# A change to a kernel

A Trainium2 kernel in raw Bass. Each change is traced through the code before it is run; then its result is given, and at the end why.

## The inputs

From the reference program:

~~~python
D_MODEL = 1024
BATCH = 1
SEQ = 2048
DEPTH = 1
CHUNK = 64
Q_BLOCK = 128
N_MEM = 256
EPS = 1e-6
ROPE_THETA = 500000.0
SB_HEADS = 8
SB_HEAD_DIM = D_MODEL // 16
SB_WIDTH = SB_HEADS * SB_HEAD_DIM
DF_HEADS = 4
DF_QK_DIM = D_MODEL // 32
DF_V_DIM = 2 * DF_QK_DIM
DF_WIDTH = DF_HEADS * DF_V_DIM
DF_ROT_DIMS = DF_QK_DIM // 4
MEM_HEADS = 4
MEM_HEAD_DIM = D_MODEL // 16
MEM_WIDTH = MEM_HEADS * MEM_HEAD_DIM
MIX_WIDTH = SB_WIDTH + DF_WIDTH + MEM_WIDTH
PROJ_SIZES = (SB_WIDTH, SB_WIDTH, SB_WIDTH, SB_WIDTH,
              2 * DF_HEADS * DF_QK_DIM, 2 * DF_HEADS * DF_QK_DIM,
              DF_WIDTH, DF_WIDTH,
              MEM_WIDTH, MEM_WIDTH)
PROJ_WIDTH = sum(PROJ_SIZES)
kernel_name = 'hymba_stickbreak_diffattn_memxattn_block'
_drawn_inputs = setup_inputs
def setup_inputs(seed: int = 0) -> dict:
    key = jax.random.key(seed)
    ks = jax.random.split(key, 12)
    f32 = jnp.float32
    x = jax.random.normal(ks[0], (BATCH, SEQ, D_MODEL), f32)
    mem = jax.random.normal(ks[1], (BATCH, N_MEM, D_MODEL), f32)
    offset = jax.random.randint(ks[2], (BATCH, 1), 0, 4096, dtype=jnp.int32)
    positions = (offset + jnp.arange(SEQ, dtype=jnp.int32)[None, :]).astype(jnp.int32)
    w_in = jax.random.normal(ks[3], (DEPTH, D_MODEL, PROJ_WIDTH), f32) * D_MODEL ** -0.5
    w_mem_kv = jax.random.normal(ks[4], (DEPTH, D_MODEL, 2 * MEM_WIDTH), f32) * D_MODEL ** -0.5
    w_out = jax.random.normal(ks[5], (DEPTH, MIX_WIDTH, D_MODEL), f32) * MIX_WIDTH ** -0.5
    g_pre = 1.0 + 0.02 * jax.random.normal(ks[6], (DEPTH, D_MODEL), f32)
    g_post = 1.0 + 0.02 * jax.random.normal(ks[7], (DEPTH, D_MODEL), f32)
    g_mem = 1.0 + 0.02 * jax.random.normal(ks[8], (DEPTH, D_MODEL), f32)
    g_subln = 1.0 + 0.02 * jax.random.normal(ks[9], (DEPTH, DF_V_DIM), f32)
    df_lambda = 0.1 * jax.random.normal(ks[10], (DEPTH, 4, DF_QK_DIM), f32)
    return {'x': x, 'mem': mem, 'positions': positions, 'w_in': w_in, 'w_mem_kv': w_mem_kv,
            'w_out': w_out, 'g_pre': g_pre, 'g_post': g_post, 'g_mem': g_mem,
            'g_subln': g_subln, 'df_lambda': df_lambda}
def setup_inputs(seed=0):
    import zlib
    import numpy as np
    out = dict(_drawn_inputs(seed))
    spreads = {}
    factors = {'g_post': 4.056, 'g_mem': 8.0, 'g_subln': 5.688, 'df_lambda': 4.744}
    for name, (base, spread) in spreads.items():
        noise = np.random.default_rng([zlib.crc32(name.encode()), seed]).standard_normal(out[name].shape)
        drawn = base * np.exp(spread * noise) if base else spread * noise
        out[name] = __import__('jax').numpy.asarray(drawn.astype(out[name].dtype))
    for name, factor in factors.items():
        out[name] = (out[name] * factor).astype(out[name].dtype)
    return out
~~~

## The kernel

This version passes the check below. Parts that the changes do not touch are left out, as marked.

~~~python
from contextlib import ExitStack
import math
import numpy as np
import concourse.bass as bass
from concourse import mybir
F32 = mybir.dt.float32
F32R = mybir.dt.float32r
BF16 = mybir.dt.bfloat16
I32 = mybir.dt.int32
ACT = mybir.ActivationFunctionType
ALU = mybir.AluOpType
AXX = mybir.AxisListType.X
P = 128
D = 1024
S = 2048
DC = D // P
SB = S // P
TQ = 512
NT = S // TQ
NMEM = 256
EPS = 1e-6
HD = 64
SB_H, DF_H, M_H = 8, 4, 4
DQ = 32
V_W = (SB_H + DF_H) * HD
WIDE, NARROW = 256, 128
N_V, N_G = V_W // WIDE, D // WIDE
C_SB = N_V + N_G
C_MK = C_SB + SB_H
C_X = C_MK + 4
# ... lines 31 to 34 left out
SB_STEPS = [(t, kb, max(0, kb - 4 * t)) for t in range(NT) for kb in range(4 * t + 4)]
N_ST = len(SB_STEPS)
SB_LAST = {t: max(i for i, s in enumerate(SB_STEPS) if s[0] == t) for t in range(NT)}
Z_BANK = (0, 1, 2, 3, 6)
SB_LEAD = 5
# ... lines 40 to 53 stand in the diff
GROUPS = (4, 4, 3, 3, 3)
GROUP_AT = tuple(sum(GROUPS[:g]) for g in range(len(GROUPS)))
N_GR = len(GROUPS)
PAIR = (SB + 1) * P
# ... lines 58 to 70 left out
def evacs(G, on_act):
    return sum((g % N_GR in EVAC_ACT) == on_act for g in range(G))
OUT_ROWS = [row for k in range(SB // 2) for row in (SB - 1 - k, k)]
WO_SLOT = {5 + 3 * k: k for k in range(DC)}
def build(nc, x, mem, positions, w_wide, w_narrow, w_out, g_pre, g_post, g_mem, g_subln,
          df_lambda, const_sq, const_col, out):
    ctx = ExitStack()
    with ctx:
        def sb(name, shape, dt, stack=ctx):
            return stack.enter_context(nc.sbuf_tensor(name, shape, dt))
        def sem(name):
            return ctx.enter_context(nc.semaphore(name))
# ... lines 83 to 87 left out
        rot_scr = dram("rot_scr", (2, P, S))
        qk_scr = dram("qk_scr", (DF_H, 2, P, S))
        ident = sb("ident", [P, P], F32)
        negtri = sb("negtri", [P, P], F32R)
        rotperm = sb("rotperm", [P, P], F32)
# ... lines 93 to 98 left out
        qk_scale = sb("qk_scale", [P, 1], F32)
        w_raw = sb("w_raw", [P, DC * WIDE], F32)
# ... lines 101 to 107 left out
        with ExitStack() as a:
            ring_r = sb("ring_r", [P, 6, TQ], F32R, a)
        ring = sb("ring", [P, 6, TQ], F32)
        v1 = sb("v1", [P, SB, HD + 1], F32)
        acc = sb("acc", [P, 2, 4, HD], F32)
        ps = ctx.enter_context(nc.psum_tensor("ps", [P, 8, 512], F32))
        with ExitStack() as first:
# ... lines 115 to 126 left out
            with ExitStack() as a:
                sb_s = sb("sb_s", [P, S], F32R, a)
                sb_ma = sb("sb_ma", [P, S], F32R, a)
                sb_mb = sb("sb_mb", [P, S], F32R, a)
                sp_hi = sb("sp_hi", [P, 4, TQ], F32R, a)
            with ExitStack() as a:
# ... lines 133 to 138 stand in the diff
                with ExitStack() as b:
                    qm_hi = sb("qm_hi", [P, S], F32R, b)
                    qm_lo = sb("qm_lo", [P, S], F32R, b)
        with ExitStack() as last:
            wo_hi = sb("wo_hi", [P, DC, D], F32R, last)
            wo_lo = sb("wo_lo", [P, DC, D], F32R, last)
            with ExitStack() as a:
                df_qk = [[sb(f"df_{n}{u}", [P, 2, S], F32R, a) for n in ("q", "k")] for u in range(2)]
                df_q, df_k = ([df_qk[u][n] for u in range(2)] for n in range(2))
# ... lines 148 to 156 left out
        mem_x, mem_h, mem_g = (ring[:, 2 * i:2 * i + 2, :].rearrange("p a b -> p (a b)") for i in range(3))
# ... lines 158 to 163 left out
        def raw(cols, dc):
            return w_raw[:, dc * cols:(dc + 1) * cols]
        spare = w_hl[:, 2 * DC * NARROW:].rearrange("p (a u n) -> p a u n", a=2, u=2)
        hi_tmp, lo_tmp = spare[:, 0], spare[:, 1]
        X_SUM, X_SRC = 4, 5
        psf = ps[:].rearrange("p b n -> p (b n)")
        def m_col(k, i):
            return small[:, 8 + 8 * k + 2 * (i % 4):10 + 8 * k + 2 * (i % 4)]
        def df_ps(j):
            return psf[:, (j % 3) * KEYS:(j % 3 + 1) * KEYS]
        def df_stat(s, k, n=1):
            return small[:, 128 + 20 * (s % 3) + k:128 + 20 * (s % 3) + k + n]
        def df_rc(b):
# ... lines 177 to 184 stand in the diff
            return small[:, 8 + 8 * k + 4 * u:8 + 8 * k + 4 * u + n]
        const_in, const_ok = sem("const_in"), sem("const_ok")
        x_in = [sem(f"x_in{u}") for u in range(4)]
        x_sq, x_var, x_ln, x_y0, x_nr, h_rows = (sem(n) for n in ("x_sq", "x_var", "x_ln", "x_y0", "x_nr", "h_rows"))
        ht_ps, ht_hi_ok, ht_lo_ok = sem("ht_ps"), sem("ht_hi_ok"), sem("ht_lo_ok")
        w_raw_in, w_hi_ok, w_lo_ok, w_free = sem("w_raw_in"), sem("w_hi_ok"), sem("w_lo_ok"), sem("w_free")
        vg_ps, vg_ok, vg_e, vg_ch = sem("vg_ps"), sem("vg_ok"), sem("vg_e"), sem("vg_ch")
        vg_out = [sem("vg_out0"), sem("vg_out1")]
        pos_in, trig_ch, trig_val, trig_out = sem("pos_in"), sem("trig_ch"), sem("trig_val"), sem("trig_out")
        sp_ps, sp_act, sp_dve = sem("sp_ps"), sem("sp_act"), sem("sp_dve")
        sb_z, sb_e, sb_ln, sb_sp, sb_hi, sb_lo, sb_cum, sb_w, sb_o, sb_acc, sb_ch = (
            sem("sb_" + n) for n in ("z", "e", "ln", "sp", "hi", "lo", "cum", "w", "o", "acc", "ch"))
        sb_zero = sem("sb_zero")
        sb_v, sb_yout = [sem("sb_v0"), sem("sb_v1")], [sem("sb_yout0"), sem("sb_yout1")]
        mm_in, mm_sq, mm_ch, mm_ln, mm_y0, mm_h, mm_ps, mm_hi, mm_lo, mm_kv, mm_ka, mm_kd = (
            sem("mm_" + n) for n in ("in", "sq", "ch", "ln", "y0", "h", "ps", "hi", "lo", "kv", "ka", "kd"))
        x_pj, m_qhi, m_qlo = sem("x_pj"), sem("m_qhi"), sem("m_qlo")
# ... lines 202 to 209 stand in the diff
        df_z, df_mn, df_b, df_e, df_st, df_kap = (sem("df_" + n) for n in ("z", "mn", "b", "e", "st", "kap"))
        df_p2s, df_a, df_t, df_at_a, df_at_d, df_o = (
            sem("df_" + n) for n in ("p2s", "a", "t", "at_a", "at_d", "o"))
        df_oc, df_ot, df_ob, df_sq, df_ss, df_f, df_var, df_ln, df_y0, df_nr, df_r, df_g, df_yok = (
            sem("df_" + n) for n in ("oc", "ot", "ob", "sq", "ss", "f", "var", "ln", "y0", "nr", "r", "g", "yok"))
        df_pad = [sem("df_pad0"), sem("df_pad1")]
        pool_go = sem("pool_go")
        lam_ch, lam_e = sem("lam_ch"), sem("lam_e")
        wo_in, wo_hi_ok, wo_lo_ok, gpost_in = [sem("wo_in0"), sem("wo_in1")], sem("wo_hi_ok"), sem("wo_lo_ok"), sem("gpost_in")
        o_xr, o_out = ([sem(f"o_{n}{u}") for u in range(2)] for n in ("xr", "out"))
        o_in = [sem(f"o_in{u}") for u in range(4)]
        o_yg, o_tps, o_thi, o_tlo, o_ps, o_sq, o_ch, o_var, o_ln, o_y0, o_nr, o_n, o_fin = (
            sem("o_" + n) for n in ("yg", "tps", "thi", "tlo", "ps", "sq", "ch", "var", "ln", "y0", "nr", "n", "fin"))
# ... lines 223 to 225 left out
        w_raw_n = w_raw[:, 0:DC * NARROW]
        @block.sync
        def _(sp):
# ... lines 229 to 234 left out
            sp.dma_start(lam_in, df_lambda.broadcast_to((P, 4 * DQ))).then_inc(const_in, 16)
# ... lines 236 to 247 left out
            sp.dma_start(w_raw[:], w_wide[0]).then_inc(w_raw_in, 16)
            load_x(3)
            for i in range(1, SB + 7):
                if i + 3 < SB:
                    load_x(i + 3)
                if i == 6:
                    sp.wait_ge(w_lo_ok, DC)
                    sp.dma_start(w_raw[:], w_wide[1]).then_inc(w_raw_in, 16)
# ... lines 256 to 262 left out
            for c in range(1, N_V):
                sp.wait_ge(w_lo_ok, c * DC + DC)
                sp.dma_start(w_raw[:], w_wide[c + 1]).then_inc(w_raw_in, 16)
                for b in range(8):
                    store_v(c, b)
            def store_gates(c):
                for b in range(8):
                    sp.wait_ge(vg_ok, c * 8 + (N_V * 8 + 8 + b + 1))
                    for r in range(2):
                        s = (2 * b + r) * P
                        sp.dma_start(gate_scr[s:s + P, bass.ts(c, WIDE)],
                                     ring[:, b % 2, r * WIDE:(r + 1) * WIDE]).then_inc(vg_out[b % 2], 16)
            with sp.Fori(0, N_G - 1) as c:
                sp.wait_ge(w_lo_ok, c * DC + (N_V + 1) * DC)
                sp.dma_start(w_raw[:], w_wide[c + (N_V + 1)]).then_inc(w_raw_in, 16)
# ... lines 278 to 281 left out
            sp.dma_start(rot_scr[0], turns[:]).then_inc(trig_out, 16)
            sp.dma_start(rot_scr[1], trig[:]).then_inc(trig_out, 16)
# ... lines 284 to 289 left out
            def stick(h, more):
                sp.wait_ge(w_lo_ok, h * DC + (C_SB + 1) * DC)
                sp.dma_start(w_raw_n, w_narrow[h + 1]).then_inc(w_raw_in, 16)
                for t in range(NT):
                    if t == NT - 1 and more:
                        sp.wait_ge(sb_o, h * N_ST + (1 + SB_STEPS.index((NT - 1, 4, 0))))
# ... lines 296 to 307 left out
            sp.dma_start(mem_x, mem[0:P, :]).then_inc(mm_in, 16)
            sp.wait_ge(mm_h, 1)
            sp.dma_start(mem_x, mem[P:2 * P, :]).then_inc(mm_in, 16)
            for c in range(C_MK, C_X + 1):
# ... lines 312 to 323 stand in the diff
                sp.wait_ge(df_hi, f + 1)
                sp.dma_start(qk_scr[h, 0, :, cols], hi_tmp[:, f % 2, :].bitcast(F32)).then_inc(qk_out[f % 2], 16)
                sp.wait_ge(df_lo, f + 1)
                sp.dma_start(qk_scr[h, 1, :, cols], lo_tmp[:, f % 2, :].bitcast(F32)).then_inc(qk_out[f % 2], 16)
            def load_qk(h):
                u, half = h % 2, S // 2
                for part, dst, row, first in ((0, df_k, 2 * DQ, 0), (0, df_q, 0, half), (1, df_k, 2 * DQ, half), (2, df_q, 0, 0)):
                    cols = slice(first, first + half)
                    for r, hl in enumerate((0, 1, 0) if dst is df_k else (0, 0, 1)):
                        sp.dma_start(dst[u][r * DQ:(r + 1) * DQ, :, cols].bitcast(F32),
                                     qk_scr[h, hl, row:row + 2 * DQ, cols].rearrange("(m p) s -> p m s", m=2)
                                     ).then_inc(df_in[u][part], 16)
# ... lines 336 to 342 stand in the diff
                    sp.wait_ge(w_lo_ok, (C_X + k) * DC)
                    sp.dma_start(w_raw_n, w_narrow[C_X + k - C_SB]).then_inc(w_raw_in, 16)
                i = slot - 3
                if 0 <= i < N_MT:
                    sp.wait_ge(m_y, i + 1)
                    c0, qb = (SB_H + DF_H + 2 * (i // SB)) * HD, i % SB
                    sp.dma_start(y_scr[qb * P:(qb + 1) * P, c0:c0 + 2 * HD].rearrange("p (a d) -> p a d", a=2),
                                 acc[:, i % 2, 0:2, :]).then_inc(m_yout[i % 2], 16)
# ... lines 351 to 365 stand in the diff
                if k >= 2:
                    sp.wait_ge(wo_lo_ok, k - 1)
                sp.dma_start(w_raw[:, (k % 2) * D:(k % 2 + 1) * D], w_out[k * P:(k + 1) * P, :]).then_inc(wo_in[k % 2], 16)
            def load_y(i):
                row, first = OUT_ROWS[i], (DF_H - 1) * SB // 4
                if i == 0:
                    for q in range(2):
                        sp.wait_ge(sb_yout[q], 1 + 16 * SB_H * NT // 2)
                        sp.wait_ge(m_yout[q], 16 * N_MT // 2)
# ... lines 375 to 427 left out
        def _(pe):
# ... lines 429 to 437 left out
            def first_chunk(t):
# ... lines 439 to 442 left out
                dst = ps[:, 4 + b % 4, r * WIDE:(r + 1) * WIDE]
# ... lines 444 to 459 left out
            with pe.Fori(1, N_V + N_G) as c:
                for b in range(8):
                    pe.wait_ge(vg_ok, c * 8 + (b + 1))
                    for r in range(2):
                        s = (2 * b + r) * P
                        dst = ps[:, b, r * WIDE:(r + 1) * WIDE]
# ... lines 466 to 474 left out
            def project(c, n, bank, done, part=None):
                for dc in range(DC) if part is None else range(2 * part, 2 * part + 2):
                    if n == 0:
                        pe.wait_ge(w_lo_ok, c * DC + (dc + 1))
                    cols = slice(n * TQ, (n + 1) * TQ)
                    pe.matmul(ps[:, bank, :], w_hi(NARROW, dc), ht_hi[:, dc, cols], start=(dc == 0), stop=False)
                    pe.matmul(ps[:, bank, :], w_hi(NARROW, dc), ht_lo[:, dc, cols], start=False, stop=False)
                    mm = pe.matmul(ps[:, bank, :], w_lo(NARROW, dc), ht_hi[:, dc, cols], start=False, stop=(dc == DC - 1))
                    if n == NT - 1 and dc < DC - 1:
                        mm.then_inc(w_free, 1)
                if part in (None, 3):
                    mm.then_inc(done, 1)
# ... lines 487 to 550 left out
            for b in range(2):
                pe.wait_ge(mm_h, b + 1)
                for dc in range(DC):
                    if dc % 4 == 0 and b == 1:
                        pe.wait_ge(mm_lo, dc // 4 + 1)
                    mm = pe.transpose(ps[:, dc // 4, (dc % 4) * P:(dc % 4 + 1) * P], mem_h[:, dc * P:(dc + 1) * P], ident[:])
                mm.then_inc(mm_ps, 1)
            pe.wait_ge(mm_lo, 4)
            for k in range(4):
                if k >= 2:
                    pe.wait_ge(mm_ka, k - 1)
                    pe.wait_ge(mm_kd, 2)
                for dc in range(DC):
                    pe.wait_ge(w_lo_ok, (C_MK + k) * DC + dc + 1)
                    for b in range(2 if k >= 2 else 1):
                        first, end = dc == 0, dc == DC - 1
                        if k < 2:
                            dst, rows = ps[:, 2 + k, 0:NMEM], slice(0, NMEM)
                            pe.matmul(dst, w_hi(NARROW, dc), mt_hi[:, dc, rows], start=first, stop=False)
                            pe.matmul(dst, w_hi(NARROW, dc), mt_lo[:, dc, rows], start=False, stop=False)
                            mm = pe.matmul(dst, w_lo(NARROW, dc), mt_hi[:, dc, rows], start=False, stop=end)
                        else:
                            dst, rows = ps[:, 2 * k + b, 0:P], slice(b * P, (b + 1) * P)
                            pe.matmul(dst, mt_hi[:, dc, rows], w_hi(NARROW, dc), start=first, stop=False)
                            pe.matmul(dst, mt_hi[:, dc, rows], w_lo(NARROW, dc), start=False, stop=False)
                            mm = pe.matmul(dst, mt_lo[:, dc, rows], w_hi(NARROW, dc), start=False, stop=end)
                    if dc < DC - 1:
# ... lines 578 to 594 stand in the diff
            for i in range(N_MT + 2):
                if i < N_MT:
                    p, qb = i // SB, i % SB
                    if qb % 4 == 0:
                        pe.wait_ge(m_qlo, i // 4 + 1)
# ... lines 600 to 606 stand in the diff
                    mm.then_inc(m_s, 1)
                if 1 <= i <= N_MT:
                    k = i - 1
                    pe.wait_ge(m_pt, max(0, k - 1))
                    pe.wait_ge(m_p, k + 1)
                    for ab in range(4):
                        mm = pe.transpose(ps[:, 4 + k % 2, ab * P:(ab + 1) * P], ring[:, k % 2, ab * P:(ab + 1) * P], ident[:])
                    mm.then_inc(m_t, 1)
                if i >= 2:
                    k = i - 2
                    p = k // SB
                    pe.wait_ge(m_y, k)
                    pe.wait_ge(m_pt, k + 1)
                    for a in range(2):
                        for b in range(2):
                            mm = pe.matmul(ps[:, 6, a * HD:(a + 1) * HD],
                                           ring[:, 2 + k % 2, (2 * a + b) * P:(2 * a + b + 1) * P],
                                           vm[:, b, (2 * p + a) * HD:(2 * p + a + 1) * HD], start=(b == 0), stop=(b == 1))
                    mm.then_inc(m_o, 1)
                for e in X_AT[i - 1]:
                    if e in X_D:
                        x_exchange(X_D.index(e))
                for e in X_AT[i]:
                    x_project(e)
            def df_scores(s, j):
                if s >= N_SL:
                    return
# ... lines 634 to 639 stand in the diff
                    part = (0, 1, 4).index(j)
                    pe.wait_ge(df_in[u][part], (96, 48, 48)[part] * (s // 16 + 1))
                if U >= 3:
                    pe.wait_ge(df_e, U - 2)
                for g in range(-(-keys // TQ)):
                    w = min(TQ, keys - g * TQ)
                    mm = pe.matmul(ps[:, 2 * (j % 3) + g, 0:w], df_q[u][:, m, row * P:(row + 1) * P],
                                   df_k[u][:, m, first + g * TQ:first + g * TQ + w], start=True, stop=True)
# ... lines 648 to 722 left out
            def out_products(i):
                u = i % 2
                pe.wait_ge(o_tlo, 2 * i + 2)
                for g in range(2):
                    if i >= 2:
                        pe.wait_ge(o_n, 2 * (i - 2) + g + 1)
                    dst, cols = ps[:, 4 + 2 * u + g, :], slice(g * 512, (g + 1) * 512)
# ... lines 730 to 743 left out
        def _(act):
# ... lines 745 to 806 left out
            def gates(c, cols):
                for b in range(8):
# ... lines 809 to 813 left out
                    nc.scalar.activation(ring[:, 2 + b % 2, :], ps[:, b, :], ACT.Exp, scale=-1.0).then_inc(vg_e, 1)
# ... lines 815 to 817 left out
            def sb_exp_z(h, i):
# ... lines 819 to 822 left out
                nc.scalar.activation(ring[:, i % 4, j0 * P:], ps[:, Z_BANK[i % 5], j0 * P:], ACT.Exp).then_inc(sb_e, 1)
            def sb_log(h, i):
                j0 = SB_STEPS[i % N_ST][2]
                act.wait_ge(sb_e, h * N_ST + (i + 1))
                nc.scalar.activation(ring[:, i % 4, j0 * P:], ring[:, i % 4, j0 * P:], ACT.Ln, bias=1.0).then_inc(sb_ln, 1)
            def sb_exp_w(h, i):
# ... lines 829 to 832 left out
                nc.scalar.activation(ring[:, 4 + i % 2, j0 * P:], ps[:, Z_BANK[i % 5], j0 * P:], ACT.Exp).then_inc(sb_w, 1)
            def sb_stack_hi(h, n, k):
                cols = slice(n % NT * TQ, (n % NT + 1) * TQ)
                act.wait_ge(sp_ps, h * NT + (n + 1))
                dst, src, scale = ((sb_ma[0:HD, cols], ps[0:HD, 7, :], HD ** -0.5), (sb_s[HD:P, cols], ps[HD:P, 7, :], 1.0),
                                   (sb_ma[HD:P, cols], ps[0:HD, 7, :], HD ** -0.5))[k]
                nc.scalar.activation(dst, src, ACT.Copy, scale=scale).then_inc(sp_act, 1)
# ... lines 840 to 865 left out
            for b in range(2):
# ... lines 867 to 871 left out
                if b:
# ... lines 873 to 875 left out
                    nc.scalar.activation(col(3, 1), col(2, 1), ACT.Exp, scale=-0.5).then_inc(mm_y0, 1)
                act.wait_ge(mm_ps, b + 1)
                for g in range(2):
                    nc.scalar.activation(mt_hi[:, 4 * g:4 * g + 4, b * P:(b + 1) * P],
                                         ps[:, g, :].rearrange("p (c s) -> p c s", c=4), ACT.Copy).then_inc(mm_hi, 1)
            for k in range(4):
                for dc in range(DC):
                    split_hi(C_MK + k + 1, NARROW, dc, (mm_kv, k + 1))
                act.wait_ge(mm_kv, k + 1)
                if k < 2:
                    nc.scalar.activation(km_hi[:, k, :], ps[:, 2 + k, 0:NMEM], ACT.Copy).then_inc(mm_ka, 1)
                else:
                    nc.scalar.activation(vm[:, :, (k - 2) * P:(k - 1) * P], ps[:, 2 * k:2 * k + 2, 0:P], ACT.Copy).then_inc(mm_ka, 1)
            def x_move(e):
                kind, k, n = X_ITEMS[e]
                act.wait_ge(x_pj, e + 1)
# ... lines 892 to 905 stand in the diff
                    act.wait_ge(qk_out[f % 2], 32 * (f // 2))
                nc.scalar.activation(hi_tmp[:, f % 2, :], ring[:, X_SUM, :], ACT.Copy).then_inc(df_hi, 1)
            for e in X_AT[-1]:
                x_move(e)
            for i in range(N_MT + 3):
                if i < N_MT:
                    act.wait_ge(m_nm, i + 1)
# ... lines 913 to 919 stand in the diff
                    k = i - 1
                    act.wait_ge(m_t, k + 1)
                    act.wait_ge(m_o, max(0, k - 1))
                    nc.scalar.activation(ring[:, 2 + k % 2, :], ps[:, 4 + k % 2, :], ACT.Copy).then_inc(m_pt, 1)
# ... lines 924 to 934 stand in the diff
                row, at0, first, keys, m = df_units(s)[j]
                if s >= 3 and j == 0:
                    act.wait_ge(df_t, (s - 2) * N_GR)
# ... lines 938 to 944 left out
                dst = (p2 if m else p1)[:, s % (3 - m), at0:at0 + keys]
                bias, total = df_stat(s, (4 if j < 4 else 6) + m), df_stat(s, (8, 10, 8, 10, 14, 14)[j] + m)
                nc.scalar.activation(dst, df_ps(j)[:, 0:keys], ACT.Exp, bias=bias, scale=-1.0, accum_out=total).then_inc(df_e, 1)
            def df_weigh(s, part):
# ... lines 949 to 954 left out
                nc.scalar.activation(x, x, ACT.Copy, scale=df_stat(s, (18, 18, 19)[part])).then_inc(df_p2s, 1)
            def df_evac(s, g):
# ... lines 957 to 963 left out
                nc.scalar.activation(at[:, G % 3, 0:w], ps[:, 6, 0:w], ACT.Copy).then_inc(df_at_a, 1)
            def df_take(s):
# ... lines 966 to 971 left out
                nc.scalar.activation(ots[:], ps[0:HD, 7, :], ACT.Copy).then_inc(df_oc, 1)
# ... lines 973 to 979 left out
                nc.scalar.activation(osq[:], osb[:, b % 2], ACT.Square).then_inc(df_sq, 1)
            def df_root(s):
                if s % 2 or not 0 <= s < N_SL:
# ... lines 983 to 988 stand in the diff
                df_exp(s, 0)
                df_exp(s, 1)
                df_square(s - 5)
# ... lines 992 to 1001 left out
                if s in WO_SLOT:
                    k = WO_SLOT[s]
                    act.wait_ge(wo_in[k % 2], 16 * (k // 2 + 1))
                    nc.scalar.activation(wo_hi[:, k, :], w_raw[:, (k % 2) * D:(k % 2 + 1) * D], ACT.Copy).then_inc(wo_hi_ok, 1)
            def out_hi(i):
# ... lines 1007 to 1010 left out
                for g in range(2):
                    nc.scalar.activation(yt_hi[:, u, 4 * g:4 * g + 4, :],
                                         ps[:, 2 * u + g, :].rearrange("p (c s) -> p c s", c=4), ACT.Copy).then_inc(o_thi, 1)
# ... lines 1014 to 1030 left out
        def _(dve):
            def split_lo(c, cols, dc):
                dve.wait_ge(w_hi_ok, c * DC + (dc + 1))
                nc.vector.tensor_tensor(w_lo(cols, dc), raw(cols, dc), w_hi(cols, dc).bitcast(F32), ALU.subtract).then_inc(w_lo_ok, 1)
            def newton(var, y0, tmp, y, chain, n):
                nc.vector.tensor_tensor(tmp, y0, y0, ALU.mult).then_inc(chain, 1)
                dve.wait_ge(chain, n + 1)
                nc.vector.tensor_tensor(tmp, tmp, var, ALU.mult).then_inc(chain, 1)
                dve.wait_ge(chain, n + 2)
                nc.vector.tensor_scalar(tmp, tmp, -0.5, 1.5, ALU.mult, ALU.add).then_inc(chain, 1)
                dve.wait_ge(chain, n + 3)
                nc.vector.tensor_tensor(y, tmp, y0, ALU.mult).then_inc(chain, 1)
                dve.wait_ge(chain, n + 4)
            dve.wait_ge(const_in, 80)
            for k, dst in enumerate((ident, negtri, rotperm, ident_b, sb_mask, df_mask_qk)):
                src = (0, 1, 2, 0, 3, 4)[k]
                nc.vector.tensor_copy(dst[:], cst[:, src, :]).then_inc(const_ok, 1)
            nc.vector.memset(v1[:, :, HD:HD + 1], 1.0).then_inc(lam_ch, 1)
            nc.vector.memset(qk_scale[0:2 * DQ, :], -DQ ** -0.5).then_inc(df_scale, 1)
            nc.vector.memset(qk_scale[2 * DQ:P, :], 1.0).then_inc(df_scale, 1)
            lam4 = lam_in.rearrange("p (a b d) -> p a b d", a=2, b=2)
            prod = ring[:, 0, 0:2 * DQ].rearrange("p (a d) -> p a d", a=2)
            nc.vector.tensor_tensor(prod, lam4[:, :, 0, :], lam4[:, :, 1, :], ALU.mult).then_inc(sb_ch, 1)
            dve.wait_ge(sb_ch, 1)
            nc.vector.tensor_reduce(small[:, 4:6], prod, AXX, ALU.add).then_inc(lam_ch, 1)
            nc.vector.tensor_scalar(gsub_b, gsub_b, 1.0 - LAMBDA_INIT, None, ALU.mult).then_inc(sb_ch, 1)
            def norm_var(t):
                dve.wait_ge(x_sq, t + 1)
                nc.vector.tensor_scalar(norm_col(1, t), norm_col(0, t), 1.0 / D, EPS, ALU.mult, ALU.add).then_inc(x_var, 1)
            def norm_rows(t):
                dve.wait_ge(x_y0, t + 1)
                newton(norm_col(1, t), norm_col(3, t), norm_col(4, t), norm_col(5, t), x_nr, t * 4)
                nc.vector.scalar_tensor_tensor(out=hb[:, t % 3, :], in0=xb[:, t % 4, :], scalar=norm_col(5, t), in1=gpre_b[:],
                                               op0=ALU.mult, op1=ALU.mult).then_inc(h_rows, 1)
# ... lines 1065 to 1094 left out
            nc.vector.tensor_scalar(ang[:], red[:].bitcast(I32), invf, None, ALU.mult).then_inc(trig_ch, 1)
            dve.wait_ge(trig_ch, 1)
            nc.vector.tensor_scalar(turns[:], ang[:], 1 / two_pi, magic, ALU.mult, ALU.add).then_inc(trig_ch, 1)
# ... lines 1098 to 1100 left out
            for k, (part, base) in enumerate(((c1, ang), (c2, red), (c3, red))):
                nc.vector.scalar_tensor_tensor(out=red[:], in0=turns[:], scalar=-part, in1=base[:],
                                               op0=ALU.mult, op1=ALU.add).then_inc(trig_ch, 1)
                dve.wait_ge(trig_ch, 4 + k)
            nc.vector.tensor_scalar(turns[:], red[:], math.pi / 2, -two_pi, ALU.is_gt, ALU.mult).then_inc(trig_ch, 1)
# ... lines 1106 to 1114 left out
            def gates(c, cols):
                for b in range(8):
# ... lines 1117 to 1126 left out
                    nc.vector.tensor_tensor(ring[:, b % 2, :], ps[:, b, :], e, ALU.mult).then_inc(vg_ok, 1)
# ... lines 1128 to 1138 left out
            def sb_add(h, i):
# ... lines 1140 to 1148 left out
                nc.vector.scalar_tensor_tensor(out=a, in0=o[:, :, HD:HD + 1].broadcast_to((P, 4 - j0, HD)), scalar=-1.0, in1=a,
                                               op0=ALU.add, op1=ALU.mult).then_inc(sb_ch, 1)
                dve.wait_ge(sb_ch, h * len(SB_MULS) + (5 + SB_MULS.index(i)))
                nc.vector.tensor_tensor(a, o[:, :, 0:HD], a, ALU.subtract).then_inc(sb_acc, 1)
            def sb_stack_lo(h, n, k):
                cols = slice(n % NT * TQ, (n % NT + 1) * TQ)
                dve.wait_ge(sp_act, h * 12 + (3 * n + 3))
                if k == 0:
                    nc.vector.scalar_tensor_tensor(out=sb_mb[HD:P, cols], in0=ps[0:HD, 7, :], scalar=HD ** -0.5,
                                                   in1=sb_ma[0:HD, cols].bitcast(F32), op0=ALU.mult, op1=ALU.subtract).then_inc(sp_dve, 1)
# ... lines 1159 to 1183 left out
            for b in range(2):
                dve.wait_ge(mm_sq, b + 1)
                nc.vector.tensor_scalar(col(1, b), col(0, b), 1.0 / D, EPS, ALU.mult, ALU.add).then_inc(mm_ch, 1)
                dve.wait_ge(mm_y0, b + 1)
                newton(col(1, b), col(3, b), col(4, b), col(5, b), mm_ch, 5 * b + 1)
                nc.vector.scalar_tensor_tensor(out=mem_h, in0=mem_x, scalar=col(5, b), in1=mem_g,
                                               op0=ALU.mult, op1=ALU.mult).then_inc(mm_h, 1)
                for g in range(2):
                    dve.wait_ge(mm_hi, 2 * b + g + 1)
                    rows = (slice(None), slice(4 * g, 4 * g + 4), slice(b * P, (b + 1) * P))
                    nc.vector.tensor_tensor(mt_lo[rows], ps[:, g, :].rearrange("p (c s) -> p c s", c=4),
                                            mt_hi[rows].bitcast(F32), ALU.subtract).then_inc(mm_lo, 1)
            for k in range(4):
                for dc in range(DC):
                    split_lo(C_MK + k + 1, NARROW, dc)
                if k < 2:
                    dve.wait_ge(mm_ka, k + 1)
                    nc.vector.tensor_tensor(km_lo[:, k, :], ps[:, 2 + k, 0:NMEM], km_hi[:, k, :].bitcast(F32), ALU.subtract).then_inc(mm_kd, 1)
            def x_lo(e):
                _, k, n = X_ITEMS[e]
# ... lines 1204 to 1222 stand in the diff
                x_lo(e)
# ... lines 1224 to 1230 stand in the diff
                if 2 <= i < N_MT + 2:
                    k = i - 2
                    dve.wait_ge(m_o, k + 1)
                    if k >= 2:
                        dve.wait_ge(m_yout[k % 2], 16 * (k // 2))
                    nc.vector.reciprocal(m_col(3, k), m_col(2, k)).then_inc(m_rc, 1)
                    dve.wait_ge(m_rc, k + 1)
                    nc.vector.tensor_tensor(acc[:, k % 2, 0:2, :],
                                            ps[:, 6, 0:2 * HD].rearrange("p (a d) -> p a d", a=2),
                                            m_col(3, k).unsqueeze(2).broadcast_to((P, 2, HD)), ALU.mult).then_inc(m_y, 1)
# ... lines 1241 to 1254 stand in the diff
                row, _, first, keys, m = df_units(s)[j]
                if s >= 3 and j == 0:
                    dve.wait_ge(df_p2s, 3 * (s - 2))
                dve.wait_ge(df_z, s * UNITS + j + 1)
                least = nc.vector.tensor_reduce(df_stat(s, (0, 2, 0, 2, 6, 6)[j] + m), df_ps(j)[:, 0:keys], AXX, ALU.min)
# ... lines 1260 to 1263 left out
            def df_stats(s):
# ... lines 1265 to 1276 left out
                nc.vector.scalar_tensor_tensor(out=df_stat(s, 18, 2), in0=df_stat(s, 16, 2), scalar=lam, in1=d[:, :, 0],
                                               op0=ALU.mult, op1=ALU.mult).then_inc(df_kap, 1)
# ... lines 1279 to 1295 left out
            def df_variance(s):
# ... lines 1297 to 1301 left out
                nc.vector.tensor_reduce(ss, osq[:], AXX, ALU.add).then_inc(df_ss, 1)
                dve.wait_ge(df_st, 3 * (2 * b + 2))
                nc.vector.tensor_tensor(r2, df_rc(b), df_rc(b), ALU.mult).then_inc(df_g, 1)
                dve.wait_ge(df_ss, b + 1)
                dve.wait_ge(df_g, 2 * b + 1)
                nc.vector.tensor_tensor(ss, ss, r2, ALU.mult).then_inc(df_g, 1)
                dve.wait_ge(df_g, 2 * b + 2)
                nc.vector.tensor_scalar(var, ss, 1.0 / HD, EPS, ALU.mult, ALU.add).then_inc(df_var, 1)
            def df_norm(s):
# ... lines 1311 to 1316 left out
                nc.vector.tensor_tensor(f, df_tmp(20, 4), df_rc(b), ALU.mult).then_inc(df_f, 1)
                dve.wait_ge(df_f, b + 1)
                if b >= 2:
                    dve.wait_ge(df_yout[b % 2], 64 * (b // 2))
                a = acc[:, b % 2]
# ... lines 1322 to 1330 stand in the diff
                df_min(s, 0)
                df_min(s, 1)
                df_stats(s - 1)
                df_evac(s - 2, 1)
# ... lines 1335 to 1342 left out
                if s in (2, 3):
                    nc.vector.memset(df_qk[1][s - 2][3 * DQ:P, :, :].bitcast(F32), 0.0).then_inc(df_pad[1], 1)
                if s - 1 in WO_SLOT:
                    k = WO_SLOT[s - 1]
                    dve.wait_ge(wo_hi_ok, k + 1)
                    nc.vector.tensor_tensor(wo_lo[:, k, :], w_raw[:, (k % 2) * D:(k % 2 + 1) * D], wo_hi[:, k, :].bitcast(F32),
                                            ALU.subtract).then_inc(wo_lo_ok, 1)
            def out_gate(i):
                dve.wait_ge(o_in[i % 4], 32 * (i // 4 + 1))
                nc.vector.tensor_tensor(yb[:, i % 4, :], yb[:, i % 4, :], gb[:, i % 4, :], ALU.mult).then_inc(o_yg, 1)
# ... lines 1353 to 1358 left out
            def out_norm(i):
# ... lines 1360 to 1363 left out
                nc.vector.tensor_scalar(col(2, u), col(5, u), 1.0 / D, EPS, ALU.mult, ALU.add).then_inc(o_var, 1)
                dve.wait_ge(o_y0, i + 1)
                newton(col(2, u), col(4, u), col(5, u), small[:, 4 + u:5 + u], o_nr, 4 * i)
                for g in range(2):
                    cols = slice(g * 512, (g + 1) * 512)
                    nc.vector.scalar_tensor_tensor(out=ob[:, u, cols], in0=ps[:, 4 + 2 * u + g, :], scalar=small[:, 4 + u:5 + u],
                                                   in1=gpost_b[:, cols], op0=ALU.mult, op1=ALU.mult).then_inc(o_n, 1)
# ... lines 1371 to 1385 left out
        def _(pool):
            with pool.Fori(0, SB_H) as h:
                for i in range(N_ST):
# ... lines 1389 to 1391 left out
                    nc.gpsimd.tensor_tensor(ring_r[:, i % 4, j0 * P:], ring[:, i % 4, j0 * P:],
                                            sp_hi[:, i % 4, j0 * P:].bitcast(F32), ALU.subtract).then_inc(sb_lo, 1)
            for f in range(len(X_D)):
                pool.wait_ge(df_hi, f + 1)
                if f >= 2:
                    pool.wait_ge(qk_out[f % 2], 32 * (f // 2))
# ... lines 1398 to 1403 stand in the diff
                    pool.wait_ge(df_p2s, 3 * s + k + 1)
                    a = p1[:, s % 3, first:end]
                    pool.sem_inc(pool_go, 1)
                    nc.gpsimd.tensor_tensor(a, a, p2[:, s % 2, first:end], ALU.subtract).then_inc(df_a, 1)
def kernel(x, mem, positions, w_in, w_mem_kv, w_out, g_pre, g_post, g_mem, g_subln, df_lambda):
# ... lines 1409 to 1426 left out
    narrow += [part["m_q"][:, k * P:(k + 1) * P] if kind == "m" else head("df_q", "df_k", k)
# ... lines 1428 to 1458 left out
~~~

## The check

Each version is built for the chip and then run in the instruction-level simulator with its race detector on. The run must end, and the outputs must be finite and agree with the reference within bounds. A version can fail by a data race, a semaphore race, a deadlock, NaN or inf, wrong values, a read of memory that it has not written, or a refusal by the build. The simulator fills memory that was never written with NaN and refuses most reads of bytes that still belong to an earlier tile. The race detector takes semaphore waits and drains, with what follows from them, as order. Queue order serves between TensorE's matmuls and transposes, except in the row-tile case below; on another engine it does not order a compute instruction's write after an earlier compute instruction's read, whatever the distance. It also counts as data races, when nothing orders them, two engines on one PSUM bank and 32-partition quadrant, reads included; two matmuls from different row tiles of one tiling mode into one bank and quadrant; and two Pool instructions in which different Q7 cores both read or both write the same 16 partitions, the cores being counted from each operand's start partition. A wait on an engine's compute instruction covers its earlier compute instructions. Most reads of SBUF or PSUM bytes last written under another tensor's name are refused, padding included.

## Change 1, to the kernel above

~~~diff
--- before.py
+++ after.py
@@ -40,14 +40,15 @@
 SB_PROJECT = ((0, 2, 5), (0, 3, 14), (1, 0, 28), (1, 1, 36))
 SB_SPLIT = 20
 SB_MULS = [i for i, s in enumerate(SB_STEPS) if s[1] > 0]
-X_ITEMS = ([("m", 0, n) for n in range(NT)] + [("d", 0, n) for n in range(NT)] + [("m", 1, n) for n in range(NT)]
-           + [("d", h, n) for h in (1, 2, 3) for n in range(NT)])
+X_ITEMS = [(kind, k, n) for kind, k in (("m", 0), ("d", 0), ("d", 1), ("m", 1), ("d", 2), ("d", 3)) for n in range(NT)]
 N_X = len(X_ITEMS) // NT
-X_SLOT = (-1, -1, 1, 2, 4, 5, 7, 8, 11, 12, 13, 16, 18, 19, 20, 21, 23, 24, 25, 26, 28, 29, 30, 31)
+X_SLOT = (-1, -1, 0, 1, 3, 4, 5, 6, 7, 8, 9, 10, 12, 13, 14, 15, 17, 18, 19, 20, 22, 23, 24, 25)
+X_BANK = (7, 2)
+X_PAIRED = 3
 X_AT = {s: [e for e in range(len(X_ITEMS)) if X_SLOT[e] == s] for s in range(-3, 40)}
 X_D = [e for e, item in enumerate(X_ITEMS) if item[0] == "d"]
 X_M = [e for e, item in enumerate(X_ITEMS) if item[0] == "m"]
-X_SPLIT = {X_SLOT[NT * k + NT - 1] + 1: k + 1 for k in range(N_X - 1)}
+X_SPLIT = {X_SLOT[NT * k + NT - 1]: k + 1 for k in range(N_X - 1)}
 N_MT = (M_H // 2) * SB
 N_SL = DF_H * SB // 2
 UNITS = 6
@@ -133,6 +134,7 @@
                 km_hi = sb("km_hi", [P, 2, NMEM], F32R, a)
                 km_lo = sb("km_lo", [P, 2, NMEM], F32R, a)
                 vm = sb("vm", [P, 2, M_H * HD], F32, a)
+                cs_odd = sb("cs_odd", [P, 2, TQ], F32, a)
                 with ExitStack() as b:
                     mt_hi = sb("mt_hi", [P, DC, NMEM], F32R, b)
                     mt_lo = sb("mt_lo", [P, DC, NMEM], F32R, b)
@@ -177,8 +179,7 @@
             return small[:, 192 + 4 * (b % 3):196 + 4 * (b % 3)]
         def df_tmp(k, n):
             return small[:, 208 + k:208 + k + n]
-        cos_c = w_raw[:, DC * NARROW:DC * NARROW + TQ]
-        sin_c = w_raw[:, DC * NARROW + TQ:DC * NARROW + 2 * TQ]
+        cos_sin = (w_raw[:, DC * NARROW:].rearrange("p (a n) -> p a n", a=2), cs_odd)
         def norm_col(k, t):
             return small[:, 8 + 8 * k + 2 * (t % 4):9 + 8 * k + 2 * (t % 4)]
         def col(k, u, n=1):
@@ -202,8 +203,9 @@
         m_s, m_mx, m_nm, m_p, m_t, m_pt, m_o, m_rc, m_y = (
             sem("m_" + n) for n in ("s", "mx", "nm", "p", "t", "pt", "o", "rc", "y"))
         m_yout = [sem("m_yout0"), sem("m_yout1")]
-        df_cs, df_x, df_px, df_t1, df_t2, df_x2, df_hi, df_lo, df_scale = (
-            sem("df_" + n) for n in ("cs", "x", "px", "t1", "t2", "x2", "hi", "lo", "scale"))
+        df_x, df_px, df_t1, df_t2, df_x2, df_hi, df_lo, df_scale = (
+            sem("df_" + n) for n in ("x", "px", "t1", "t2", "x2", "hi", "lo", "scale"))
+        df_cs = [sem("df_cs0"), sem("df_cs1")]
         qk_out = [sem("qk_out0"), sem("qk_out1")]
         df_v, df_yout = ([sem(f"df_{n}{u}") for u in range(2)] for n in ("v", "yout"))
         df_in = [[sem(f"df_in{u}_{part}") for part in range(3)] for u in range(2)]
@@ -312,12 +314,12 @@
                 sp.wait_ge(w_lo_ok, (c + 1) * DC)
                 sp.dma_start(w_raw_n, w_narrow[c + 1 - C_SB]).then_inc(w_raw_in, 16)
             def load_cos_sin(f):
-                if f:
-                    sp.wait_ge(df_t1, f)
-                    sp.wait_ge(df_t2, f)
+                if f >= 2:
+                    sp.wait_ge(df_t1, f - 1)
+                    sp.wait_ge(df_t2, f - 1)
                 n = X_ITEMS[X_D[f]][2]
-                for q, dst in enumerate((cos_c, sin_c)):
-                    sp.dma_start(dst, rot_scr[q, :, n * TQ:(n + 1) * TQ]).then_inc(df_cs, 16)
+                for q in range(2):
+                    sp.dma_start(cos_sin[f % 2][:, q, :], rot_scr[q, :, n * TQ:(n + 1) * TQ]).then_inc(df_cs[f % 2], 16)
             def store_qk(f):
                 _, h, n = X_ITEMS[X_D[f]]
                 cols = slice(n * TQ, (n + 1) * TQ)
@@ -336,7 +338,8 @@
             def load_df_v(h):
                 dst = v2[:] if h % 2 else v1[:, :, 0:HD]
                 sp.dma_start(dst, v_rows[h + SB_H]).then_inc(df_v[h % 2], 16)
-            load_cos_sin(0)
+            for f in range(2):
+                load_cos_sin(f)
             for slot in range(N_MT + 4):
                 if slot - 1 in X_SPLIT and X_SPLIT[slot - 1] + 1 < N_X:
                     k = X_SPLIT[slot - 1] + 1
@@ -351,15 +354,18 @@
                 for e in X_AT[slot - 2]:
                     if e in X_D:
                         f = X_D.index(e)
-                        if f + 1 < len(X_D):
-                            load_cos_sin(f + 1)
+                        if f + 2 < len(X_D):
+                            load_cos_sin(f + 2)
                         store_qk(f)
+                if slot == X_SLOT[-1] + 3:
+                    for u in range(2):
+                        sp.wait_ge(qk_out[u], 32 * NT // 2)
+                    sp.wait_ge(x_pj, len(X_ITEMS))
+                    load_qk(0)
+                    load_df_v(0)
             for u in range(2):
                 sp.wait_ge(qk_out[u], 32 * len(X_D) // 2)
-            sp.wait_ge(x_pj, len(X_ITEMS))
             sp.wait_ge(m_y, N_MT)
-            load_qk(0)
-            load_df_v(0)
             load_df_v(1)
             load_qk(1)
             def load_wo(k):
@@ -578,17 +584,18 @@
                         mm.then_inc(w_free, 1)
                 mm.then_inc(mm_kv, 1)
             def x_project(e):
-                kind, k, n = X_ITEMS[e]
-                if e:
-                    before = sum(x < e for x in X_D)
-                    if e - 1 in X_D:
-                        pe.wait_ge(df_t2, before)
+                if e >= 2:
+                    differential = sum(x <= e - 2 for x in X_D)
+                    if e - 2 in X_D:
+                        pe.wait_ge(df_x, differential)
                     else:
-                        pe.wait_ge(m_qlo, e - before)
-                project(C_X + e // NT, n, 7, x_pj)
+                        pe.wait_ge(m_qlo, e - 1 - differential)
+                project(C_X + e // NT, X_ITEMS[e][2], X_BANK[e % 2], x_pj)
             def x_exchange(f):
+                pe.wait_ge(df_t2, f)
                 pe.wait_ge(df_x, f + 1)
-                pe.matmul(ps[:, 7, :], rotperm[:], ring[:, X_SRC, :], start=True, stop=True).then_inc(df_px, 1)
+                pe.matmul(ps[:, X_PAIRED, :], rotperm[:], ring[:, X_SRC, :], start=True, stop=True).then_inc(df_px, 1)
+            pe.wait_ge(mm_kd, 2)
             pe.wait_ge(mm_ka, 4)
             for e in X_AT[-1]:
                 x_project(e)
@@ -600,7 +607,7 @@
                     pe.wait_ge(m_p, max(0, i - 1))
                     cols = slice(qb * P, (qb + 1) * P)
                     for a in range(2):
-                        dst, half = ps[:, 2 * (i % 2) + a, 0:NMEM], slice(a * HD, (a + 1) * HD)
+                        dst, half = ps[:, a, i % 2 * NMEM:(i % 2 + 1) * NMEM], slice(a * HD, (a + 1) * HD)
                         pe.matmul(dst, qm_hi[half, cols], km_hi[half, p, :], start=True, stop=False)
                         pe.matmul(dst, qm_hi[half, cols], km_lo[half, p, :], start=False, stop=False)
                         mm = pe.matmul(dst, qm_lo[half, cols], km_hi[half, p, :], start=False, stop=True)
@@ -634,6 +641,9 @@
                 row, _, first, keys, m = df_units(s)[j]
                 u = df_pair(s)[0] % 2
                 U = s * UNITS + j
+                if s == 0 and j == 0:
+                    pe.wait_ge(m_y, N_MT)
+                    pe.wait_ge(df_x2, len(X_D))
                 if s in (0, 8) and j == 0:
                     pe.wait_ge(df_pad[u], 2)
                 if s % 8 == 0 and j in (0, 1, 4):
@@ -892,14 +902,14 @@
                 if kind == "m":
                     if k:
                         act.wait_ge(m_s, 4 * n + 4)
-                    nc.scalar.activation(qm_hi[:, n * TQ:(n + 1) * TQ], ps[:, 7, :], ACT.Copy, scale=HD ** -0.5).then_inc(m_qhi, 1)
+                    nc.scalar.activation(qm_hi[:, n * TQ:(n + 1) * TQ], ps[:, X_BANK[e % 2], :], ACT.Copy, scale=HD ** -0.5).then_inc(m_qhi, 1)
                     return
                 f = X_D.index(e)
                 if f == 0:
                     act.wait_ge(df_scale, 2)
                 if f:
                     act.wait_ge(df_x2, f)
-                nc.scalar.activation(ring[:, X_SRC, :], ps[:, 7, :], ACT.Copy, scale=qk_scale[:]).then_inc(df_x, 1)
+                nc.scalar.activation(ring[:, X_SRC, :], ps[:, X_BANK[e % 2], :], ACT.Copy, scale=qk_scale[:]).then_inc(df_x, 1)
             def x_hi(f):
                 act.wait_ge(df_x2, f + 1)
                 if f >= 2:
@@ -913,7 +923,7 @@
                     act.wait_ge(m_t, max(0, i - 1))
                     act.wait_ge(m_y, max(0, i - 3))
                     for a in range(2):
-                        e = nc.scalar.activation(ring[:, i % 2, a * NMEM:(a + 1) * NMEM], ps[:, 2 * (i % 2) + a, 0:NMEM],
+                        e = nc.scalar.activation(ring[:, i % 2, a * NMEM:(a + 1) * NMEM], ps[:, a, i % 2 * NMEM:(i % 2 + 1) * NMEM],
                                                  ACT.Exp, bias=m_col(1, i)[:, a:a + 1], accum_out=m_col(2, i)[:, a:a + 1])
                     e.then_inc(m_p, 1)
                 if 1 <= i <= N_MT:
@@ -924,11 +934,11 @@
                 for e in X_AT[i - 1] if i else []:
                     if e in X_D:
                         x_hi(X_D.index(e))
-                for e in X_AT[i]:
-                    x_move(e)
                 if i in X_SPLIT:
                     for dc in range(DC):
                         split_hi(C_X + X_SPLIT[i], NARROW, dc, (x_pj, NT * X_SPLIT[i]))
+                for e in X_AT[i]:
+                    x_move(e)
             def df_exp(s, j):
                 if s >= N_SL:
                     return
@@ -983,6 +993,8 @@
                     return
                 rsqrt_of(df_tmp(4, 4), df_tmp(8, 4), df_tmp(12, 4), df_var, s // 2 + 1, df_ln, df_y0)
             act.wait_ge(m_y, N_MT)
+            for u in range(2):
+                act.wait_ge(qk_out[u], 32 * len(X_D) // 2)
             for s in range(N_SL + 6):
                 df_evac(s - 2, 0)
                 df_take(s - 4)
@@ -1204,19 +1216,19 @@
                 g = k * NT + n
                 cols = slice(n * TQ, (n + 1) * TQ)
                 dve.wait_ge(m_qhi, g + 1)
-                nc.vector.scalar_tensor_tensor(out=qm_lo[:, cols], in0=ps[:, 7, :], scalar=HD ** -0.5,
+                nc.vector.scalar_tensor_tensor(out=qm_lo[:, cols], in0=ps[:, X_BANK[e % 2], :], scalar=HD ** -0.5,
                                                in1=qm_hi[:, cols].bitcast(F32), op0=ALU.mult, op1=ALU.subtract).then_inc(m_qlo, 1)
             def x_cosine(f):
                 dve.wait_ge(df_x, f + 1)
-                dve.wait_ge(df_cs, 32 * (f + 1))
+                dve.wait_ge(df_cs[f % 2], 32 * (f // 2 + 1))
                 if f:
                     dve.wait_ge(df_hi, f)
                     dve.wait_ge(df_lo, f)
-                nc.vector.tensor_tensor(ring[:, X_SUM, :], ring[:, X_SRC, :], cos_c, ALU.mult).then_inc(df_t1, 1)
+                nc.vector.tensor_tensor(ring[:, X_SUM, :], ring[:, X_SRC, :], cos_sin[f % 2][:, 0, :], ALU.mult).then_inc(df_t1, 1)
             def x_rotate(f):
                 dve.wait_ge(df_px, f + 1)
                 dve.wait_ge(df_t1, f + 1)
-                nc.vector.tensor_tensor(ring[:, X_SRC, :], ps[:, 7, :], sin_c, ALU.mult).then_inc(df_t2, 1)
+                nc.vector.tensor_tensor(ring[:, X_SRC, :], ps[:, X_PAIRED, :], cos_sin[f % 2][:, 1, :], ALU.mult).then_inc(df_t2, 1)
                 dve.wait_ge(df_t2, f + 1)
                 nc.vector.tensor_tensor(ring[:, X_SUM, :], ring[:, X_SUM, :], ring[:, X_SRC, :], ALU.add).then_inc(df_x2, 1)
             for e in X_AT[-1]:
@@ -1224,7 +1236,7 @@
             for i in range(N_MT + 3):
                 if i < N_MT:
                     dve.wait_ge(m_s, i + 1)
-                    nc.vector.tensor_reduce(m_col(0, i), ps[:, 2 * (i % 2):2 * (i % 2) + 2, 0:NMEM], AXX, ALU.max).then_inc(m_mx, 1)
+                    nc.vector.tensor_reduce(m_col(0, i), ps[:, 0:2, i % 2 * NMEM:(i % 2 + 1) * NMEM], AXX, ALU.max).then_inc(m_mx, 1)
                     dve.wait_ge(m_mx, i + 1)
                     dve.wait_ge(m_p, max(0, i - 3))
                     nc.vector.tensor_scalar(m_col(1, i), m_col(0, i), -1.0, None, ALU.mult).then_inc(m_nm, 1)
@@ -1241,14 +1253,14 @@
                 for e in X_AT[i - 1] if i else []:
                     if e in X_D:
                         x_rotate(X_D.index(e))
+                if i in X_SPLIT:
+                    for dc in range(DC):
+                        split_lo(C_X + X_SPLIT[i], NARROW, dc)
                 for e in X_AT[i]:
                     if e in X_D:
                         x_cosine(X_D.index(e))
                     else:
                         x_lo(e)
-                if i in X_SPLIT:
-                    for dc in range(DC):
-                        split_lo(C_X + X_SPLIT[i], NARROW, dc)
             def df_min(s, j):
                 if s >= N_SL:
                     return
@@ -1322,9 +1334,6 @@
                 nc.vector.tensor_tensor(a, osb[:, b % 2], f.unsqueeze(2).broadcast_to((P, 4, HD)), ALU.mult).then_inc(df_r, 1)
                 dve.wait_ge(df_r, b + 1)
                 nc.vector.tensor_tensor(a, a, gsub_b.unsqueeze(1).broadcast_to((P, 4, HD)), ALU.mult).then_inc(df_yok, 1)
-            dve.wait_ge(x_pj, len(X_ITEMS))
-            for x in df_qk[0]:
-                nc.vector.memset(x[3 * DQ:P, :, :].bitcast(F32), 0.0).then_inc(df_pad[0], 1)
             for q in range(2):
                 dve.wait_ge(m_yout[q], 16 * N_MT // 2)
             for s in range(N_SL + 6):
@@ -1398,6 +1407,9 @@
                 pool.sem_inc(pool_go, 1)
                 nc.gpsimd.tensor_tensor(lo_tmp[:, f % 2, :], ring[:, X_SUM, :], hi_tmp[:, f % 2, :].bitcast(F32),
                                         ALU.subtract).then_inc(df_lo, 1)
+            pool.wait_ge(x_pj, len(X_ITEMS))
+            for x in df_qk[0]:
+                nc.gpsimd.memset(x[3 * DQ:P, :, :].bitcast(F32), 0.0).then_inc(df_pad[0], 1)
             for s in range(N_SL):
                 h, big, small = df_pair(s)
                 for k, (first, end) in enumerate(((0, KEYS), (KEYS, (big + 1) * P), ((big + 1) * P, PAIR))):
~~~

### Trace

1. The diff, in order.
- Constants: `X_ITEMS` reordered to m0, d0, d1, m1, d2, d3; new `X_SLOT`; `X_BANK = (7, 2)`; `X_PAIRED = 3`; `X_SPLIT` keyed one slot earlier.
- New SBUF buffer `cs_odd` [P, 2, 512] F32, 4 KiB per partition; `cos_c`/`sin_c` become the pair `cos_sin`.
- Semaphore `df_cs` becomes two.
- SP: `load_cos_sin` runs two ahead; `load_qk(0)` and `load_df_v(0)` move to slot 28.
- PE: `x_project` waits on item e-2 and alternates banks 7 and 2; `x_exchange` writes bank 3; a `mm_kd` wait is added.
- PE memory scores: `ps[:, 2 * (i % 2) + a, 0:NMEM]` becomes `ps[:, a, i % 2 * NMEM:...]`, so banks 0-3 become halves of banks 0 and 1. ACT's Exp and DVE's max follow.
- PE `df_scores`: waits on `m_y` and `df_x2` at the start.
- ACT and DVE: projection reads follow `X_BANK`; the splits move ahead of the moves; ACT gains `qk_out` waits.
- DVE loses the memset of `df_qk[0]`; Pool gains it after `x_pj`.

2. Schedule constants. `X_SLOT` gives e=0..3 → -1, -1, 0, 1; e=4..11 → 3..10; e=12..15 → 12..15; e=16..23 → 17..20 and 22..25. `X_SPLIT` = {1:1, 6:2, 10:3, 15:4, 20:5}. Could a split wait for a projection that PE has not reached? At i=1 ACT waits `x_pj` ≥ 4. PE issues e=3 in its iteration 1, after `m_qlo` ≥ 2 (3-1-0), which the moves of e=0 and e=1 before the loop supply. The wait can be met.

3. Second query block, e=12..15. ACT waits `m_s` ≥ 4n+4; for e=15 that is 16, from scores(15), which PE issues ahead of e=15's projection in iteration 15. Scores(16) need `m_qlo` ≥ 5, which comes from e=12 in slot 12. No cycle here.

4. Rotation chain. Is `ring[:, X_SRC, :]` overwritten too soon? `x_move` for f≥1 waits `df_x2` ≥ f, after the rotate that last used it. `x_exchange(1)` at i=5 waits `df_t2` ≥ 1 and `df_x` ≥ 2, so bank 3 has been read by DVE before PE rewrites it. For f=0 the wait on `df_t2` is 0, harmless at first use. PE's e=6 into bank 7 waits `df_x` ≥ 1, the move of e=4, also in bank 7. These banks are guarded.

5. Cosine tables. f=0 and f=1 load into different buffers with different semaphores. f=2 waits `df_t1` ≥ 1 and `df_t2` ≥ 1, the readers of f=0. DVE waits `df_cs[f % 2]` ≥ 32*(f//2+1): 32, 32, 64. For f=2, SP issues its increments only after DVE consumed f=0's 32, so each wait can be met only by its own loads.

6. Memory scores. The rows that matter on PE, all printed, are the start of iteration i: `pe.wait_ge(m_qlo, i // 4 + 1)` on every fourth slot, then `pe.wait_ge(m_p, max(0, i - 1))`, then the six matmuls and `mm.then_inc(m_s, 1)`. `m_p` ≥ i-1 says Exp of tiles 0..i-2 is complete. The old code placed tiles i and i-1 in banks 0,1 and 2,3, so this two-deep wait sufficed. Now tile 0 occupies columns 0:256 of banks 0 and 1, tile 1 columns 256:512 of the same banks.

Do the bytes collide? Tile 2 rewrites tile 0's half after `m_p` ≥ 1, so byte reuse is ordered. Bank use is another question.

7. Bank question, run by hand. PE iteration 0: scores(0) into banks 0 and 1, `m_s` becomes 1. No transpose or product. `X_AT[-1]` holds m items, so no exchange. `X_AT[0]` is e=2: wait `m_qlo` ≥ 1 (2-1-0), then the bank 7 projection. PE iteration 1: qb=1 gives no `m_qlo` wait; `m_p` ≥ 0 is free; scores(1) write banks 0 and 1, partitions 0-127.

Meanwhile DVE, on `m_s` ≥ 1, runs `tensor_reduce(m_col(0, 0), ps[:, 0:2, 0:256])` on banks 0 and 1, all four quadrants. Then ACT, on `m_nm` ≥ 1, runs Exp on `ps[:, a, 0:256]`.

Does any wait order these reads before scores(1)? `m_qlo` ≥ 1 for e=2 comes from DVE's pre-loop `x_lo(0)`, ahead of the reduce in DVE's program, so it orders nothing later. `w_lo_ok` for chunk C_X also predates the loop. The wait `pe.wait_ge(m_p, k + 1)` with k=0 stands after scores(1), guarding only the transpose. So nothing orders PE's write of banks 0 and 1 against DVE's read or ACT's reads of tile 0. The Trainium skill's PSUM page states that two engines on one bank and quadrant collide even at disjoint columns, so the half-bank separation does not protect them.

8. Middle trip, i=11. Scores(11) wait `m_p` ≥ 10, tiles 0..9 done. DVE's reduce(10) and ACT's Exp(10) read banks 0 and 1. PE's iteration 10 waited at most for `m_p` ≥ 10, `m_y` ≥ 8 and exchange semaphores; DVE runs rotate(6) of iteration 10 after reduce(10), and `df_t2` for it is not awaited before scores(11). The pair is unordered again. Last trip, i=31: the projection items have ended at slot 25, the wait is `m_p` ≥ 30, and tile 30's readers stay unordered. DVE and ACT form another pair: reduce(1) waits `m_s` ≥ 2 and `m_p` ≥ 0, while Exp(0) may still read bank 0.

9. Remaining places. The Pool memset of `df_qk[0]` rows 96:128 targets SBUF, legal for Pool, and precedes PE through `df_pad`; the region it aliases lies in unprinted allocation lines, though it waits for all projections. SP's early `load_qk(0)` waits `x_pj` ≥ 24 and `qk_out` ≥ 64 each, four stores of two DMAs per parity for f=0..7. The stores of `d0` and `d1` are f=0..7, so head 0 is covered. `df_scores` waits `m_y` ≥ 32 and `df_x2` ≥ 16 before reusing banks 0-3. `cs_odd` takes 4 KiB; the total cannot be formed from the printed lines.

10. Weighing. No deadlock appears in the traced slots, and the rotation data stay ordered. The packing of both score tiles into banks 0 and 1 leaves PE's scores(1) unordered with DVE's max and ACT's Exp of tile 0, on every schedule as far as semaphores go, and it recurs each slot. The forecast is a data race in the form of a PSUM bank conflict, at the second memory tile; a build refusal over space is the lesser alternative.

Verdict before the run: it fails with a data race (chance of passing: 4 in 100).

### Result

The version failed with a data race.

~~~text
PsumBankConflict: PSUM bank conflict (core 0): PE WRITE(ps) and the earlier DVE READ(ps) both use PSUM bank 0, partitions 0-31, and nothing orders them: the earlier instruction is DVE instruction #1742 and engine PE is only synchronized with DVE instructions through #1740.
Prior Instruction I-12949 : DVE TensorReduce wait:S[m_s]>=1 out=[dt.float32@small_set+8:[[256, 128], [1, 2]]] in=[dt.float32@ps_set:[[4096, 128], [512, 2], [1, 256]]] op=AluOpType.max axis=AxisListType.X  update:S[m_mx]++1
Current Instruction I-3525 :  PE Matmult wait:S[m_p]>=0 out=[dt.float32@ps_set+256:[[4096, 128], [1, 256]]] in=[dt.float32r@km_hi_set:[[512, 64], [1, 256]], dt.float32r@qm_hi_set+128:[[2048, 64], [1, 128]]] start_tensor_calc=True stop_tensor_calc=False tile_size=(64, 128) tile_position=(0, 0) 
~~~

## Trying a fix

Step 7 found it: DVE #1742 is tile 0's max on bank 0; PE, synchronized through #1740, starts tile 1 after `m_p` >= 0. PE needs `m_p` >= i. Likewise, Pool's memset from partition 96 puts core 0 where core 6 wrote `lo_tmp`; it needs `df_lo`.

~~~diff
--- before.py
+++ after.py
@@ -605,5 +605,5 @@
                     if qb % 4 == 0:
                         pe.wait_ge(m_qlo, i // 4 + 1)
-                    pe.wait_ge(m_p, max(0, i - 1))
+                    pe.wait_ge(m_p, i)
                     cols = slice(qb * P, (qb + 1) * P)
                     for a in range(2):
@@ -1409,4 +1409,5 @@
                                         ALU.subtract).then_inc(df_lo, 1)
             pool.wait_ge(x_pj, len(X_ITEMS))
+            pool.wait_ge(df_lo, len(X_D))
             for x in df_qk[0]:
                 nc.gpsimd.memset(x[3 * DQ:P, :, :].bitcast(F32), 0.0).then_inc(df_pad[0], 1)
~~~

`m_p` >= i covers Exp(i-1), which follows max(i-1) through `m_nm`, so both readers leave banks 0 and 1 before scores(i). This also orders max(i) after Exp(i-1). Exp(i-1) needs only PE iterations up to i-1, so no cycle appears. `df_lo` >= 16 orders the last four subtractions before the memset. No buffer grows. Early loads of head 0 over left-out allocations remain the main risk. Chance of passing: 82 in 100.

The patched version passed the check.

The pass confirms that `m_p` >= i orders tile i's scores behind both readers of tile i-1; the patched version was not run on a chip. It cures the fault and keeps the two-bank packing, but gives up running scores(i) beside the previous tile's max and Exp. The added `df_lo` wait follows the printed rule for Pool cores. Only the last subtraction, f=15, needs it: before f=15 Pool waits for `df_hi` >= 16, which ACT raises after `df_x2` >= 16, and DVE raises that after its wait for `df_lo` >= 15 in `x_cosine(15)`, so every subtraction up to f=14 is covered. No run tested this wait alone.

## Why change 1 failed

The rule is bank and 32-partition quadrant, not bytes; the check states it, and so does the Trainium skill's PSUM page. Before the change, `2 * (i % 2) + a` gave adjacent tiles different banks, which made a two-deep wait enough.

That page measured a TensorE write against a VectorE read at disjoint columns raising the collision error; the accesses must overlap in time.

The trace in hindsight. The forecast was right, and its cause is the message's pair. Step 7 decided it.

Step 8 is false in "Exp(0) may still read bank 0" at reduce(1). Before reduce(1), DVE runs `x_lo(2)`, which waits `m_qhi` >= 3, and ACT issues that move after Exp(0). Its "`m_p` ≥ 0" as a wait of reduce(1) is false too: that wait stands after the reduce. Other trips do leave this pair unordered: before reduce(3), DVE meets no wait that covers Exp(2). Its list of what PE "waited at most for" in iteration 10 leaves out `m_pt` >= 9; that is an ACT copy issued before Exp(10), so the pair stays unordered as step 8 says.

Step 9 is false in "four stores of two DMAs per parity for f=0..7". A wait of 64 is two `store_qk` calls per parity, f=0..3, which is all of head 0. It also leaves out the Pool cores when it calls the memset legal.

The failing run stopped at the bank conflict. The patched version ran to the end, so the 4 KiB of `cs_odd` fit and the early loads of head 0 passed the check.

To carry over. When a change packs two buffers in flight into one PSUM bank and 32-partition quadrant, check that each engine's access to one half is ordered with the others' accesses to the other half; a wait two tiles back that protected separate banks does not do so.
